# A change to a kernel

A Trainium2 kernel in raw Bass. Each change is traced through the code before it is run; then its result is given, and at the end why.

## The inputs

From the reference program:

~~~python
D_MODEL = 1024
BATCH = 1
SEQ = 512
DEPTH = 2
CHUNK = 64
N_A_LAYERS = DEPTH // 2
N_B_LAYERS = DEPTH - N_A_LAYERS
RWKV_HEAD = 64
RWKV_HEADS = D_MODEL // RWKV_HEAD
DECAY_LORA = 64
A_LORA = 64
GATE_LORA = 160
LNX_EPS = 64e-5
DA_HEAD_DIM = 64
DA_HEADS = D_MODEL // (2 * DA_HEAD_DIM)
DA_V_DIM = 2 * DA_HEAD_DIM
ROPE_DIM = DA_HEAD_DIM // 4
ROPE_THETA = 500000.0
Q_BLOCK = 128
SUBLN_EPS = 1e-5
D_FF = ((8 * D_MODEL + 3 * 256 - 1) // (3 * 256)) * 256
NORM_EPS = 1e-6
MIX_WIDTH = D_MODEL
BRANCH = MIX_WIDTH // 2
GLA_HEADS = 4
GLA_DK = BRANCH // 2 // GLA_HEADS
GLA_DV = BRANCH // GLA_HEADS
GLA_RANK = 16
GLA_TAU = 16.0
GLA_CHUNK = 64
SGU_GROUPS = 4
SGU_CHUNK = 128
SGU_CH = BRANCH // SGU_GROUPS
RET_HEADS = 4
RET_DK = BRANCH // 2 // RET_HEADS
RET_DV = BRANCH // RET_HEADS
RET_CHUNK = 128
ROPE_BASE = 10000.0
POOL_WINDOWS = (2, 4, 8, 16)
POOL_CH = BRANCH // len(POOL_WINDOWS)
DN_ALPHA = (2 * DEPTH) ** 0.25
DN_BETA = (8 * DEPTH) ** -0.25
LN_EPS = 1e-5
def setup_inputs(seed=0):
    out = dict(first_inputs(seed))
    for name, value in second_inputs(seed + 1).items():
        if name != "x":
            out[name + "_2"] = value
    return out
def setup_inputs(seed=0):
    import zlib
    import numpy as np
    out = dict(_drawn_inputs(seed))
    spreads = {}
    factors = {'rw_w1': 3.249,
     'rw_w2': 3.244,
     'rw_lnx_w': 3.751,
     'kv_g': 3.315,
     'k_norm_g': 5.156,
     'da_q_norm_g': 4.976,
     'da_lam_q2': 3.169,
     'da_subln_g': 5.336,
     'l0_b_a_2': 8.0,
     'l0_gla_norm_g_2': 3.67,
     'l0_sgu_ln_g_2': 8.0,
     'l0_sgu_ln_b_2': 31.238,
     'l0_b_s_2': 3.28,
     'l1_ret_norm_g_2': 3.806,
     'l1_pool_scale_2': 8.0,
     'l1_ln_b_2': 2.806}
    for name, (base, spread) in spreads.items():
        noise = np.random.default_rng([zlib.crc32(name.encode()), seed]).standard_normal(out[name].shape)
        drawn = base * np.exp(spread * noise) if base else spread * noise
        out[name] = __import__('jax').numpy.asarray(drawn.astype(out[name].dtype))
    for name, factor in factors.items():
        out[name] = (out[name] * factor).astype(out[name].dtype)
    return out
~~~

## The kernel

This version passes the check below. Parts that the changes do not touch are left out, as marked.

~~~python
from contextlib import ExitStack
import numpy as np
import concourse.bass as bass
from concourse import mybir
F32 = mybir.dt.float32
F32R = mybir.dt.float32r
BF16 = mybir.dt.bfloat16
I32 = mybir.dt.int32
ALU = mybir.AluOpType
ACT = mybir.ActivationFunctionType
AX = mybir.AxisListType
P = 128
# ... lines 13 to 31 left out
CST = {n: i * P for i, n in enumerate(CST_PARTS)}
# ... lines 33 to 37 left out
def host_constants():
    p = np.arange(P)
    same = (p[:, None] // 64) == (p[None, :] // 64)
# ... lines 41 to 76 left out
    for g, w in enumerate(POOL_WINDOWS):
# ... lines 78 to 100 left out
        at = P * HEAD_SLOT[h]
# ... lines 102 to 172 left out
PL = make_plan()
X_LAST = ("a1", "w1", "k", "r", "g1", "v", "o", "gu0", "q", "kv", "ao", "gu1", "ega", "eo", "ogc", "oo")
XV = {n: i for i, n in enumerate(("xa", "xw", "xk", "xr", "xg", "xv", "y", "ffn0", "qin", "kvin", "attn", "ffn1",
# ... lines 176 to 182 left out
    name, at, cnt, ks = PL.steps[s]
# ... lines 184 to 193 left out
        self.before = {}
# ... lines 195 to 199 left out
        self.before[key] = [self.user[b] for b in banks if b in self.user]
# ... lines 201 to 344 left out
    sc(1)
    for i in range(HEADS // 2 * TT):
        if i + 2 < HEADS // 2 * TT:
            sc(i + 2)
        if i and i % TT == 0:
            j.add(("ot", i // TT - 1), 7, "A")
        j.add(("pt", i), 6, "A")
    j.add(("ot", HEADS // 2 - 1), 7, "A")
    j.add(("osq",), 4, "A")
    for k in range(KT):
        j.add(("oinv", k), 5 + k % 2, "D")
    j.step("ao")
    j.add(("rms", 3), 6, "A")
    j.step("gu1")
    j.step("dn1")
    for n in ("eq", "ek", "elr"):
        j.step(n)
    j.add(("za", 0), 4, "D")
    j.add(("za", 1), 5, "D")
    for n in ("ev", "esv", "eu", "egb", "ega"):
        j.step(n)
    for n in range(48):
        for what, i in EVEN_AT.get(n, ()):
            if what == "ks":
                j.add(("gkt", i), 4, "A")
                j.add(("gs", i), (6, 7), "D")
            elif what == "gu":
                j.add((what, i), 5, "D")
            elif what in ("go", "svT"):
                j.add((what, i), 4 if what == "go" else 6 + i % 2, "A")
            elif what in ("smean", "gorb"):
                j.add((what, i), 6 + i % 2, "D")
            elif what in ("srb", "sg"):
                j.add((what, i), 4 + i % 2, "D")
            elif what == "sq" and i == 3:
                j.add(("gosq",), 4, "A")
                j.add(("svar",), 5, "A")
            elif what == "wsT":
                j.add(("wsT",), 6, "D")
    j.step("eo")
    j.add(("lm", 0), 6, "D")
    j.add(("lv", 0), 7, "A")
    for n in ("oq", "ok", "ov", "op", "ogd", "ogc"):
        j.step(n)
    for n in range(48):
        for what, i in ODD_AT.get(n, ()):
            if what == "ks":
                j.add(("rkt", i), 4, "D")
                j.add(("rs", i), (6, 7), "D")
            elif what == "rt":
                j.add((what, i), 4 + i % 2, "D")
            elif what in ("ru", "pool"):
                j.add((what, i), 5, "D")
            elif what == "ro":
                j.add((what, i), 4, "A")
            elif what in ("rmean", "rrb"):
                j.add((what, i), 6 + i % 2, "D")
            elif what == "sq" and i == 3:
                j.add(("rvar",), 4, "A")
    j.step("oo")
    j.add(("lm", 1), 6, "D")
    j.add(("lv", 1), 7, "A")
    for i in range(2):
        for t in range(TT):
            j.add(("out", t, i), 2 + t, "AD"[t % 2])
    return j
NDMA = {"g1": 1, "elr": 1}
def raw_count(n):
    return sum(NDMA.get(PL.slots[q][0], 2) for q in range(n % 2, n + 1, 2))
def regions(n, t):
    name = PL.slots[n][0]
    v = t[:, :].rearrange("p (k c) -> p k c", k=8)
    if name in ("a1", "elr"):
        return [v[:, :, 0:128]]
    if name == "g1":
        return [v[:, :, 0:160]]
    if name == "a2":
        return [t[:, 0:1024]]
    if name == "g2":
        return [t[:, 0:1024], t[96:128, 1024:2048]]
# ... lines 425 to 430 stand in the diff
    with ctx:
        base = (nc.sbuf_base + 31) // 32 * 32
        end = nc.sbuf_usable_end
        top = [base]
        def size(shape, dt):
            n = 2 if dt == BF16 else 4
            for s in shape[1:]:
                n *= s
            return (n + 31) // 32 * 32
        def at(name, shape, dt, offset):
            assert offset + size(shape, dt) <= end, (name, offset + size(shape, dt) - end)
            return nc.alloc_sbuf_tensor_at(name, shape, dt, offset=offset)
        def sb(name, shape, dt=F32):
            r = at(name, shape, dt, top[0])
            top[0] += size(shape, dt)
            return r
        def sem(name):
            return ctx.enter_context(nc.semaphore(name))
        x = sb("x", [P, KT, S])
        xf = sb("xf", [P, 2, S])
        rt = sb("rt", [P, S])
        cst = sb("cst", [P, NCST])
        heads_r = sb("heads_r", [16, D], F32R)
        pv = sb("pv", [P, P + NROWS_B])
        omu = sb("omu", [P, 48])
        oka = sb("oka", [P, KT])
        col = sb("col", [P, 28])
        raw_at = top[0]
        weight_raw = [sb(f"weight_raw{i}", [P, 2048]) for i in range(2)]
        w_at = top[0]
        w_hi = [sb(f"w_hi{i}", [P, 2048], F32R) for i in range(2)]
        w_lo = [sb(f"w_lo{i}", [P, 2048], F32R) for i in range(2)]
        x_at = top[0]
        X_hi = sb("X_hi", [P, KT, S], F32R)
        X_lo = sb("X_lo", [P, KT, S], F32R)
        arena = top[0]
        def here(offset):
            spot = [offset]
            def alloc(name, shape, dt=F32):
                r = at(name, shape, dt, spot[0])
                spot[0] += size(shape, dt)
                return r
            alloc.spot = spot
            return alloc
        a_ = here(arena)
        xtok = a_("xtok", [P, TT, D])
        prow = [a_("prow0", [P, P]), a_("prow1", [NROWS_B, P])]
        heads_f = a_("heads_f", [16, D])
        lamr = a_("lamr", [1, 256])
        lamp = a_("lamp", [1, 128])
        a_ = here(arena)
        h_sb = a_("h_sb", [P, KT, S + 1])
        kf = a_("kf", [P, KT, S])
        raf = here(a_.spot[0])("raf", [P, 2 * KT, S])
        rf = a_("rf", [P, KT, S])
        af = a_("af", [P, KT, S])
        u0 = a_("u0", [P, KT, S])
        vt = here(arena)("vt", [P, TT, D])
        sgf_at = a_.spot[0]
        sgf = a_("sgf", [P, 2, S])
        kn_lo = here(sgf_at)("kn_lo", [16, S], F32R)
        kn_hi = here(sgf_at + size([P, S], F32))("kn_hi", [16, S], F32R)
        keep = a_("keep", [P, S])
        pchunk = a_("pchunk", [P, KT, NCH])
        mid_hi = a_("mid_hi", [P, S], F32R)
        mid_lo = a_("mid_lo", [P, S], F32R)
        midf_at = a_.spot[0]
        midf = a_("midf", [P, S])
        lvl = here(midf_at)("lvl", [P, len(CORE_MASKS), CH])
        xs = here(midf_at + size([P, len(CORE_MASKS), CH], F32))("xs", [P, KT, CH])
        Ti = here(midf_at - 2 * size([P, S], F32))("Ti", [P, 2, 2, 4, CH])
        b_ = here(midf_at - 2 * size([P, S], F32))
        grow = [b_("grow0", [P, S]), b_("grow1", [P, S])]
        mixk = [rt, here(midf_at + size([P, len(CORE_MASKS), CH], F32))("mixk", [P, S])]
        b_ = here(x_at + size([P, KT, S], F32))
        btok = b_("btok", [P, D])
        ktok = b_("ktok", [P, D])
        state = [b_(f"state{i}", [P, KT, CH]) for i in range(2)]
        us = b_("us", [P, 2, KT, CH])
        b_ = here(w_at)
# ... lines 511 to 599 left out
        lo_ready = sem("lo_ready")
# ... lines 601 to 700 left out
        def _(sp):
            def weight_src(n):
# ... lines 703 to 711 left out
                r = weight_raw[n % 2]
# ... lines 713 to 732 left out
            def fill(n):
                if n >= 2:
                    sp.wait_ge(lo_ready, n - 1)
# ... lines 736 to 740 left out
            def fill_ffn(layer):
                n0 = PL.first_slot[f"gu{layer}"]
                src = t["ffn_w_gu"][layer].rearrange("(k p) (g c) -> p k g c", p=P, g=2)
                with sp.Fori(0, FT // 2) as i:
                    for j in range(2):
                        sp.wait_ge(lo_ready, n0 + j - 1 + 2 * i)
                        d3 = wv(weight_raw[(n0 + j) % 2])
                        for g in range(2):
                            sp.dma_start(d3[:, :, P * g:P * g + P],
                                         src[:, :, g, bass.ds(256 * i + 128 * j, 128)]).then_inc(
                                             raw_full[(n0 + j) % 2], 16)
                n0 = PL.first_slot[f"dn{layer}"]
                wd = t["ffn_w_down"][layer].rearrange("(k p) c -> p k c", p=P)
                with sp.Fori(0, 2) as i:
                    for j in range(6):
                        sp.wait_ge(lo_ready, n0 + j - 1 + 6 * i)
                        ks = 8 if j % 3 < 2 else 6
                        for k0, k1 in ((0, 4), (4, ks)):
                            sp.dma_start(wv(weight_raw[(n0 + j) % 2])[:, k0:k1, :],
                                         wd[:, 8 * (j % 3) + k0:8 * (j % 3) + k1,
                                            bass.ds(512 * i + 256 * (j // 3), 256)]
                                         ).then_inc(raw_full[(n0 + j) % 2], 16)
            sp.dma_start(cst[:, :], t["c_main"]).then_inc(cst_in, 16)
            for i in range(4):
                sp.dma_start(xtok[:, :, 256 * i:256 * i + 256],
                             t["x"][0].rearrange("(t p) d -> p t d", p=P)[:, :, 256 * i:256 * i + 256]
                             ).then_inc(x_in[i], 16)
            fill(0)
            fill(1)
            for i, rows in enumerate((ROWS_A, ROWS_B)):
                r = 0
                for name, n in rows:
                    src = t[name]
                    if name in ("k_norm_g", "da_q_norm_g"):
                        src = src if len(src.shape) == 1 else src[0]
                        for half in range(2):
                            sp.dma_start(prow[i][r:r + 1, 64 * half:64 * half + 64],
                                         src.rearrange("(a b) -> a b", a=1)).then_inc(rows_in, 16)
                    else:
                        dims = " ".join("abc"[:len(src.shape)])
                        flat = src.rearrange(f"{dims} -> ({dims})") if len(src.shape) > 1 else src
                        sp.dma_start(prow[i][r:r + n, :], flat.rearrange("(r c) -> r c", c=P)).then_inc(rows_in, 16)
                    r += n
            for i, name in enumerate(("da_lam_q1", "da_lam_k1", "da_lam_q2", "da_lam_k2")):
                sp.dma_start(lamr[0:1, 64 * i:64 * i + 64], t[name]).then_inc(lam_in, 16)
            sp.dma_start(heads_f[:, :], t["c_heads"]).then_inc(heads_in, 16)
            sp.dma_start(keep[:, :], t["c_keep"]).then_inc(keep_in, 16)
            for name in ("k", "r", "g1", "v"):
                fill_product(name)
            sp.wait_ge(mid_l, 2)
            sp.dma_start(lvl[:, :, :], t["c_levels"].rearrange("p (n c) -> p n c", c=CH)).then_inc(lvl_in, 16)
            wait_job(sp, ("Y", NCH - 1))
            fill_product("g2")
            fill_product("o")
            fill_ffn(0)
            fill_product("q")
            wait_product(sp, "dn0")
            sp.dma_start(rope[:, :, :], t["c_rope"].rearrange("p (a s) -> p a s", a=2)).then_inc(rope_in, 16)
            for name in ("kk", "kv", "ao"):
                fill_product(name)
            fill_ffn(1)
            fill_product("eq")
            wait_product(sp, "dn1")
            sp.dma_start(keep_e[:, :], t["c_keep"]).then_inc(small_in, 16)
            sp.dma_start(wa2[:, :], t["l0_w_a2_2"]).then_inc(small_in, 16)
            sp.dma_start(ws[:, :, :], t["l0_w_s_2"].rearrange("g t s -> t g s")).then_inc(small_in, 16)
            sp.dma_start(bsr[0:1, :], t["l0_b_s_2"].rearrange("(a g) t -> a (g t)", a=1)).then_inc(small_in, 16)
            for name in ("ek", "elr", "ev", "esv", "eu", "egb", "ega", "eo"):
                fill_product(name)
            fill_product("oq")
            wait_product(sp, "eo")
            sp.dma_start(posi[:, :], t["positions_2"].to_broadcast([P, S])).then_inc(pos_in, 16)
            sp.dma_start(cret[:, :], t["c_ret"]).then_inc(odd_in, 16)
            sp.dma_start(wpl[:, :, :], t["l1_w_pool_2"].rearrange("g c d -> c g d")).then_inc(odd_in, 16)
            for name in ("ok", "ov", "op", "ogd", "ogc", "oo"):
                fill_product(name)
            for i in range(2):
                for tt in range(TT):
                    c = slice(S * i, S * i + S)
                    wait_job(sp, ("out", tt, i))
                    sp.dma_start(out.rearrange("a (t p) d -> p (a t) d", p=P)[:, tt, c], ost[:, tt, c]
                                 ).then_inc(out_sem, 16)
            sp.wait_ge(out_sem, 16 * 2 * TT)
        @block.gpsimd
        def _(pool):
            seq = [0]
            def link(ins):
                seq[0] += 1
                ins.then_inc(pool_seq, 1)
                pool.wait_ge(pool_seq, seq[0])
# ... lines 831 to 838 stand in the diff
                if len(parts) > 1:
                    pool.wait_ge(lo_ready, n + 1)
            def low_product(name):
                for i in range(sum(1 for q in PL.slots if q[0] == name)):
                    low(PL.first_slot[name] + i)
            def low_ffn(layer):
                n0 = PL.first_slot[f"gu{layer}"]
                with pool.Fori(0, FT // 2) as i:
                    for j in range(2):
                        low(n0 + j, 2 * i)
                n0 = PL.first_slot[f"dn{layer}"]
                with pool.Fori(0, 2) as i:
                    for j in range(6):
                        low(n0 + j, 6 * i)
            for name in ("a1", "a2"):
                low_product(name)
            low(PL.first_slot["k"])
            for i in range(1, 4):
                low(PL.first_slot["k"] + i)
                for k in range(4 * i - 4, min(4 * i, KT)):
                    pool.wait_ge(w_sum, k + 1)
                    pool.tensor_tensor(u0[:, k, :], rf[:, k, :], u0[:, k, :], ALU.subtract).then_inc(w_before, 1)
            for name in ("r", "g1", "v"):
                low_product(name)
            pool.wait_ge(kstep, step_end(PL.first["v"] + 3))
            for i in range(2):
                ins = pool.memset(state[i][:, :, :], 0.0)
            ins.then_inc(zero_ready, 1)
            pool.wait_ge(lvl_in, 16)
            for tt in range(TT):
                wait_job(pool, ("AtX", tt))
                for g in range(2):
                    for slot in range(2):
                        part = TT2[1][:, g, slot, 1, :, :]
                        pool.tensor_tensor(part, part, mask("eye", 4), ALU.add).then_inc(f_ready, 1)
                pool.wait_ge(at_copied, tt + 1)
                for lv in range(2, NLV + 1):
                    if lv >= 3:
                        wait_done(pool, ("G", tt, lv - 2, 1))
                    elif tt:
                        wait_done(pool, ("G", tt - 1, 4, 1))
                    pool.tensor_tensor(whole(Lm[(lv + 1) % 2]), whole(At), mask(f"lv{lv}"),
                                       ALU.mult).then_inc(level_ready, 1)
            low_product("g2")
            low_product("o")
            low_ffn(0)
            for name in ("q", "kk", "kv", "ao"):
                low_product(name)
            low_ffn(1)
            for name in ("eq", "ek", "elr", "ev", "esv", "eu", "egb", "ega"):
                low_product(name)
            wait_product(pool, "egb")
            for g in range(4):
                pool.tensor_tensor(mix[:, 4 + g, :], mix[:, 4 + g, :], egb[:, g, :], ALU.mult).then_inc(gate_p, 1)
            low_product("eo")
            wait_product(pool, "eo")
            pool.memset(opp[:, :, 0:PAD], 0.0).then_inc(pad_p, 1)
            for name in ("oq", "ok", "ov", "op", "ogd"):
                low_product(name)
            pool.wait_ge(pad_p, 1)
            pool.wait_ge(rot_done, 4)
            link(pool.memset(psh[:, :, 0:PAD], 0.0))
            wait_product(pool, "op")
            for g in range(4):
                if g >= 1:
                    pool.wait_ge(win_d, g)
                src = opp[:, g, :]
                for i in range(g + 1):
                    dst = psh[:, i % 2, :]
                    sh = 1 << i
                    ins = pool.tensor_tensor(dst[:, PAD:PAD + S], src[:, PAD:PAD + S],
                                             src[:, PAD - sh:PAD - sh + S], ALU.add)
                    if i < g:
                        link(ins)
                    src = dst
                ins.then_inc(win_p, 1)
                if g in (1, 3):
                    low(PL.first_slot["ogc"] + g // 2)
            low_product("oo")
        @block.scalar
        def _(act):
            seq = [0]
            def link(ins):
                seq[0] += 1
                ins.then_inc(act_seq, 1)
                act.wait_ge(act_seq, seq[0])
# ... lines 925 to 938 left out
            def high(n, raw_dyn=0, k_dyn=0):
# ... lines 940 to 942 left out
                for r, h in zip(regions(n, weight_raw[n % 2]), regions(n, w_hi[n % 2])):
# ... lines 944 to 994 left out
            def plain_last(name, dst, then=None, func=ACT.Copy, tokens=False, parts=None):
                for i in range(PL.count[name]):
# ... lines 997 to 1000 left out
                    for k in range(KT if parts is not None else 0):
                        parts(8 * i + k)
# ... lines 1003 to 1297 left out
            link(ins)
            link(act.activation(gw[:, 0:2, :], gw[:, 0:2, :], ACT.Exp, scale=-1.0))
# ... lines 1300 to 1344 left out
            for p_, (name, dst, func) in enumerate((("eu", mix[:, 4:8, :], ACT.Gelu_apprx_tanh),
                                                    ("egb", egb, ACT.Silu), ("ega", ega, ACT.Silu))):
                plain_last(name, dst, func=func, parts=lambda n: even_part(16 * p_ + n))
# ... lines 1348 to 1376 left out
            for p_, (name, dst, func) in enumerate((("op", opp[:, :, PAD:PAD + S], ACT.Copy),
                                                    ("ogd", ogd, ACT.Silu), ("ogc", ogc, ACT.Silu))):
                plain_last(name, dst, func=func, parts=lambda n: odd_part(16 * p_ + n))
# ... lines 1380 to 1390 left out
        def _(dve):
            seq = [0]
            def link(ins):
                seq[0] += 1
                ins.then_inc(dve_seq, 1)
                dve.wait_ge(dve_seq, seq[0])
            def x_low1(v, k, src=None):
                dve.wait_ge(xhi_ready, xready(v, k))
                f = src[:, k, :] if src is not None else xf[:, (8 * v + k) % 2, :]
                dve.tensor_tensor(X_lo[:, k, :], f, X_hi[:, k, :].bitcast(F32), ALU.subtract).then_inc(xlo_ready, 1)
# ... lines 1401 to 1434 left out
            def ffn(layer):
                s0 = PL.first[f"gu{layer}"]
                with dve.Fori(0, FT // 2) as i:
                    for j in range(2):
# ... lines 1439 to 1447 left out
                        dve.tensor_tensor(hb_lo[:, h1, :], xf[:, j:j + 1, :], hb_hi[:, h1, :].bitcast(F32),
                                          ALU.subtract).then_inc(ff_lo, 1)
# ... lines 1450 to 1460 left out
            def layer_norm(n):
# ... lines 1462 to 1472 left out
                for k in range(KT):
                    dve.tensor_tensor(x[:, k, :], x[:, k, :], rt[:, :], ALU.subtract).then_inc(ln_c, 1)
                wait_job(dve, ("lv", n))
                link(dve.reciprocal(rt[:, :], rt[:, :]))
# ... lines 1477 to 1483 left out
            def head_inverse(key, count, hi, lo):
# ... lines 1485 to 1487 left out
                dve.tensor_tensor(lo[:, :], rt[0:16, :], hi[:, :].bitcast(F32), ALU.subtract).then_inc(kn_l, 1)
# ... lines 1489 to 1492 left out
            link(dve.tensor_scalar(omu[:, :], pv[:, PV["rw_mu"]:PV["rw_mu"] + 48], -1.0, 1.0, ALU.mult, ALU.add))
            link(dve.tensor_scalar(oka[:, :], pv[:, PV["rw_k_a"]:PV["rw_k_a"] + KT], -1.0, 1.0, ALU.mult, ALU.add))
            dve.wait_ge(lam_in, 64)
            l4 = lamr[0:1, :].rearrange("p (a b c) -> p a b c", a=2, b=2)
            link(dve.tensor_tensor(lamp[0:1, :].rearrange("p (a c) -> p a c", a=2), l4[:, :, 0, :], l4[:, :, 1, :],
# ... lines 1498 to 1505 left out
            def mixed(v, mu):
                def produce(k, f):
                    if v == 2:
                        link(dve.tensor_scalar(f, h_sb[:, k, 1:S + 1], omu[:, 8 * mu + k:8 * mu + k + 1], None,
# ... lines 1510 to 1515 left out
            def mid_low(n, rows):
                dve.wait_ge(mid_h, n)
                dve.tensor_tensor(mid_lo[rows, :], midf[rows, :], mid_hi[rows, :].bitcast(F32),
                                  ALU.subtract).then_inc(mid_l, 1)
# ... lines 1520 to 1571 left out
            link(dve.tensor_scalar(kn, kn, 1e-12, None, ALU.max))
            dve.reciprocal(kn, kn).then_inc(kn_f, 1)
            dve.wait_ge(kn_h, 1)
            dve.tensor_tensor(kn_lo[:, :], kn, kn_hi[:, :].bitcast(F32), ALU.subtract).then_inc(kn_l, 1)
# ... lines 1576 to 1646 left out
            dve.tensor_tensor(sg_lo[:, 0, :], sgf[:, 0, :], sg_hi[:, 0, :].bitcast(F32), ALU.subtract)
            dve.tensor_tensor(sg_lo[96:128, 1, :], sgf[96:128, 1, :], sg_hi[96:128, 1, :].bitcast(F32), ALU.subtract)
            dve.tensor_tensor(bon_lo[:, :], rt[0:16, :], bon_hi[:, :].bitcast(F32), ALU.subtract).then_inc(sg_l, 1)
            for k in range(KT):
                key = ("gmean", k)
                wait_done(dve, key)
                dve.tensor_tensor(rf[:, k, :], rf[:, k, :], bank(job_banks(key)[0]),
                                  ALU.subtract).then_inc(job_d, 1)
# ... lines 1655 to 1657 left out
            dve.tensor_tensor(gn_lo[:, :], rn, gn_hi[:, :].bitcast(F32), ALU.subtract).then_inc(kn_l, 1)
            v = XV["y"]
            for k in range(KT):
# ... lines 1661 to 1671 left out
                link(dve.tensor_tensor(pt8[:, 2 + k % 2, :], pt8[:, 2 + k % 2, :], pt8[:, 4 + k % 2, :], ALU.add))
# ... lines 1673 to 1689 left out
            link(dve.tensor_tensor(col[:, 2:3], col[:, 1:2], col[:, 0:1], ALU.subtract))
            dve.tensor_scalar(col[:, 3:4], col[:, 2:3], -LAM_INIT, None, ALU.add)
            link(dve.tensor_scalar(col[:, 12:13], pcol("da_subln_g"), 1.0 - LAM_INIT, None, ALU.mult))
# ... lines 1693 to 1706 left out
            def att_part(n_, w, src, g, n):
                for what, k in ATT_AT.get(n, ()):
                    key = (what, w, k)
                    if what == "inv":
# ... lines 1711 to 1713 left out
                        dve.tensor_tensor(n_lo[:, :], rth[:, :], n_hi[:, :].bitcast(F32),
                                          ALU.subtract).then_inc(kn_l, 1)
# ... lines 1716 to 1723 left out
            def rotate(n_, src, key, k):
                link(dve.tensor_tensor(tq2[:, 0, :], src[:, k, :], rope[:, 0, :], ALU.mult))
# ... lines 1726 to 1738 left out
            for i in range(-2, n_i):
                if i >= 0:
# ... lines 1741 to 1743 left out
                    link(dve.reciprocal(col[:, 16 + q:18 + q], col[:, 16 + q:18 + q]))
                    dve.tensor_scalar(Pb[:, q, 0:N], Pb[:, q, 0:N], col[:, 16 + q:17 + q], None, ALU.mult)
                    link(dve.tensor_tensor(col[:, 17 + q:18 + q], col[:, 17 + q:18 + q], col[:, 3:4], ALU.mult))
# ... lines 1747 to 1749 left out
                if i + 2 < n_i:
# ... lines 1751 to 1754 left out
                    link(dve.memset(psum[0:64, b:b + 2, N - CH:N], -1e30))
                    link(dve.tensor_reduce(col[:, 14:16], psum[:, b:b + 2, 0:N], AX.X, ALU.max))
# ... lines 1757 to 1776 left out
            for m in range(2):
# ... lines 1778 to 1783 left out
                link(dve.tensor_tensor(gw[:, 2 + m, :], gw[:, 2 + m, :], gw[:, m, :], ALU.subtract))
# ... lines 1785 to 1793 left out
            def even_part(n):
                for what, i in EVEN_AT.get(n, ()):
# ... lines 1796 to 1821 left out
                    elif what == "smean":
                        dve.tensor_tensor(esv[:, i, :], esv[:, i, :], ps, ALU.subtract).then_inc(job_d, 1)
                    elif what == "inv":
# ... lines 1825 to 1828 left out
                        dve.tensor_tensor(en_lo[:, :], root, en_hi[:, :].bitcast(F32), ALU.subtract).then_inc(kn_l, 1)
# ... lines 1830 to 1859 left out
            link(dve.tensor_copy(orw[:, 0, :], posi[:, :]))
            link(dve.tensor_scalar(orw[:, 0, :], orw[:, 0, :], cst[:, C_INVF:C_INVF + 1], None, ALU.mult))
            link(dve.tensor_scalar(orw[:, 1, :], orw[:, 0, :], 1.0 / (2.0 * np.pi), None, ALU.mult))
            link(dve.tensor_scalar(orw[:, 1, :], orw[:, 1, :], ROUND, None, ALU.add))
            link(dve.tensor_scalar(orw[:, 1, :], orw[:, 1, :], -ROUND, None, ALU.add))
            for part in TWO_PI:
                link(dve.scalar_tensor_tensor(out=orw[:, 0, :], in0=orw[:, 1, :], scalar=-part, in1=orw[:, 0, :],
# ... lines 1867 to 1869 left out
            link(dve.tensor_tensor(csn[:, 0, :], csn[:, 0, :], csn[:, 0, :], ALU.mult))
            link(dve.tensor_scalar(csn[:, 0, :], csn[:, 0, :], -2.0, 1.0, ALU.mult, ALU.add))
# ... lines 1872 to 1874 left out
            def odd_part(n):
                for what, i in ODD_AT.get(n, ()):
# ... lines 1877 to 1880 left out
                    if what == "rt":
                        dve.tensor_tensor(orw[:, 1, :], ps, csn[:, 1, :], ALU.mult).then_inc(job_d, 1)
                        link(dve.tensor_tensor(orw[:, 0, :], oqk[:, i, :], csn[:, 0, :], ALU.mult))
                        ins = dve.tensor_tensor(oqk[:, i, :], orw[:, 0, :], orw[:, 1, :], ALU.add)
                        if i < 2:
                            link(ins)
# ... lines 1887 to 1918 left out
                    elif what == "win":
# ... lines 1920 to 1922 left out
                        dve.scalar_tensor_tensor(out=omix[:, 4 + i, 16:S], in0=src[:, 16:S], scalar=1.0 / w,
                                                 in1=opp[:, i, PAD + 16:PAD + S], op0=ALU.mult, op1=ALU.subtract)
                        if i:
                            dve.wait_ge(win_d, i)
                        link(dve.tensor_tensor(pool16[:, :], src[:, 0:16],
                                               cst[:, C_CNT + 16 * i:C_CNT + 16 * i + 16], ALU.mult))
                        dve.tensor_tensor(omix[:, 4 + i, 0:16], pool16[:, :], opp[:, i, PAD:PAD + 16],
                                          ALU.subtract).then_inc(win_d, 1)
# ... lines 1931 to 1934 left out
                    elif what == "rmean":
                        dve.tensor_tensor(omix[:, i, :], omix[:, i, :], ps, ALU.subtract).then_inc(job_d, 1)
# ... lines 1937 to 1957 left out
        def _(pe):
# ... lines 1959 to 1972 left out
            def features(s, v=None, xh=None, xl=None, m_count=2, cols=None, dyn=0, check=True,
                         tile_ready=None, parts=None):
# ... lines 1975 to 1979 left out
                for k in range(ks):
                    if parts is not None:
                        parts(k)
                    n = at + k // 8
                    if k % 8 == 0:
                        pe.wait_ge(lo_ready, n + 1 + dyn)
# ... lines 1986 to 1989 left out
                    whi, wlo = wv(w_hi[n % 2]), wv(w_lo[n % 2])
# ... lines 1991 to 2007 left out
            def tokens(s, v=None, parts=None):
# ... lines 2009 to 2011 left out
                pe.wait_ge(lo_ready, at + 1)
                whi, wlo = wv(w_hi[at % 2]), wv(w_lo[at % 2])
                for k in range(ks):
                    if parts is not None:
                        parts(k)
# ... lines 2017 to 2052 left out
            def beside(name, i):
                def part(k):
# ... lines 2055 to 2070 left out
                return part
            features(PL.first["a1"], XV["xa"], m_count=1)
            features(PL.first["w1"], XV["xw"], m_count=1)
            for name, rows, n in (("a2", slice(64, 128), 1), ("w2", slice(0, 64), 2)):
                for i in range(4):
# ... lines 2076 to 2078 left out
                    if i == 0:
                        pe.wait_ge(lo_ready, at + 1)
                        pe.wait_ge(mid_l, n)
                    for m in range(2):
                        c = slice(P * (2 * i + m), P * (2 * i + m) + P)
                        ins = three(bank(step_banks(s)[m]), (w_hi[at % 2][rows, c], w_lo[at % 2][rows, c]),
                                    (mid_hi[rows, :], mid_lo[rows, :]), True, True)
                    ins.then_inc(kstep, 1)
            for name in ("k", "r"):
                for i in range(4):
                    features(PL.first[name] + i, XV["x" + name] if i == 0 else None, parts=beside(name, i))
# ... lines 2090 to 2262 left out
            for k in range(KT):
# ... lines 2264 to 2271 left out
                if k % 2 == 0:
# ... lines 2273 to 2275 left out
                    pe.wait_ge(lo_ready, at + 1)
                    for m in range(2):
                        c = slice(P * (k + m), P * (k + m) + P)
                        c2 = slice(1024 + P * (k + m), 1024 + P * (k + m) + P)
                        three(bank(step_banks(s)[m]), (w_hi[at % 2][:, c], w_lo[at % 2][:, c]),
                              (sg_hi[:, 0, :], sg_lo[:, 0, :]), True, False)
                        ins = three(bank(step_banks(s)[m]), (w_hi[at % 2][96:128, c2], w_lo[at % 2][96:128, c2]),
# ... lines 2283 to 2319 left out
            for i in range(4):
                features(PL.first["kk"] + i, XV["kvin"] if i == 0 else None,
                         parts=lambda k: att_part("q", aq, 8 * i + k))
            for i in range(4):
                tokens(PL.first["kv"] + i, parts=lambda k: att_part("k", ak, 8 * i + k))
# ... lines 2325 to 2410 left out
            def even_part(n):
                for what, i in EVEN_AT.get(n, ()):
# ... lines 2413 to 2425 left out
                    elif what == "sq":
# ... lines 2427 to 2429 left out
                        for q, key in enumerate((("gosq",), ("svar",))):
# ... lines 2431 to 2461 left out
            for i in range(6):
                name = EVEN_BESIDE[i // 2]
                features(PL.first[name] + i % 2, parts=lambda k: even_part(8 * i + k))
# ... lines 2465 to 2531 left out
            for i in range(6):
                name = ODD_BESIDE[i // 2]
                features(PL.first[name] + i % 2, parts=lambda k: odd_part(8 * i + k))
# ... lines 2535 to 2552 left out
def kernel(**inputs):
# ... lines 2554 to 2559 left out
    for name in _INS:
        a = _np.ascontiguousarray(inputs[name])
        arrays[f"in_{name}"] = a
        t[name] = nc.dram_tensor(f"in_{name}", a.shape, _mybir.dt.from_np(a.dtype), kind="ExternalInput").ap()
    for name, a in host_constants().items():
        arrays[name] = a
        t[name] = nc.dram_tensor(name, a.shape, _mybir.dt.from_np(a.dtype), kind="ExternalInput").ap()
# ... lines 2567 to 2569 left out
~~~

## The check

Each version is built for the chip and then run in the instruction-level simulator with its race detector on. The run must end, and the outputs must be finite and agree with the reference within bounds. A version can fail by a data race, a semaphore race, a deadlock, NaN or inf, wrong values, a read of memory that it has not written, or a refusal by the build. The simulator fills memory that was never written with NaN and refuses most reads of bytes that still belong to an earlier tile.

## Change 1, to the kernel above

~~~diff
--- before.py
+++ after.py
@@ -425,6 +425,10 @@
     if name in ("dn0", "dn1") and PL.slots[n][1] % 3 == 2:
         return [v[:, 0:6, :]]
     return [t[:, :]]
+def pieces(r):
+    if len(r.shape) == 3:
+        return [r[:, k:k + 1, :] for k in range(r.shape[1])]
+    return [r[:, c:c + 256] for c in range(0, r.shape[1], 256)]
 def build(nc, t, out):
     JB = make_jobs()
     ctx = ExitStack()
@@ -831,8 +835,9 @@
             def low(n, dyn=0):
                 pool.wait_ge(hi_ready, n + 1 + dyn)
                 parts = list(zip(regions(n, weight_raw[n % 2]), regions(n, w_hi[n % 2]), regions(n, w_lo[n % 2])))
-                for i, (r, h, l) in enumerate(parts):
-                    ins = pool.tensor_tensor(l, r, h.bitcast(F32), ALU.subtract)
+                for i, part in enumerate(parts):
+                    for r, h, l in zip(*(pieces(q) for q in part)):
+                        ins = pool.tensor_tensor(l, r, h.bitcast(F32), ALU.subtract)
                     if i < len(parts) - 1:
                         link(ins)
                 ins.then_inc(lo_ready, 1)
~~~

### Trace

1. Hunk 1 adds `pieces(r)`: a 3-D region is cut along dim 1 into `[.., 1, ..]` views, and a 2-D region into 256-column views. Hunk 2 alters Pool's `low`: one subtract per region becomes one per piece over `weight_raw[n % 2]`, `w_hi[n % 2]` and `w_lo[n % 2]`. `link(ins)` and `ins.then_inc(lo_ready, 1)` stay, now attached to the last piece of each region. No allocation, PSUM bank or semaphore is added.

2. Shapes from `regions`. Default `t[:, :]` is [128, 2048]: c = 0, 256, ..., 1792, eight pieces. `a2` is [128, 1024]: four. `g2` gives [128, 1024] and [32, 1024]: four and four. `a1` and `elr` are [128, 8, 128]: k = 0..7, eight pieces of [128, 1, 128]. `g1` gives eight of [128, 1, 160]. A `dn` slot with index % 3 == 2 gives [128, 6, 256]: six pieces.

3. Is any column missed or cut short? 2048 = 8 × 256 and 1024 = 4 × 256 leave no remainder, and the 3-D cut runs to `r.shape[1]`. All three regions of a part come from the same `regions(n, ...)` layout, so `zip` pairs equal lists. The union of the pieces equals the old single write.

4. Are the operands legal? Each piece keeps dim 0 whole, so g2's second region still starts at partition 96 in every operand. `r[:, k:k + 1, :]` slices a view as `wv(weight_raw[...])[:, k0:k1, :]` already does. `h.bitcast(F32)` now acts on a sliced view, the form DVE uses in `X_hi[:, k, :].bitcast(F32)`. Piece offsets are 1024-byte multiples, so fp32 alignment holds; all operands are SBUF, which GpSimd may access.

5. Which `ins` carries the increment? For one region, the inner loop leaves `ins` at its last piece; `i < len(parts) - 1` is false, then `ins.then_inc(lo_ready, 1)` fires once. For g2, i = 0 ends on columns 768:1024, and `link(ins)` increments `pool_seq` and waits; i = 1 ends on 1792:2048 and gets `lo_ready`. So n = 0 still raises `lo_ready` to 1, and a slot n to n + 1. The added pieces carry no increment, so thresholds `n + 1 + dyn` and `lo_ready, n - 1` are still exact, both on the first trip and inside `low_ffn`'s `Fori`.

6. Can `lo_ready` rise while pieces 0..6 are unfinished? PE reads all of `w_lo` after `pe.wait_ge(lo_ready, n + 1 + dyn)`, and SP refills raw after `sp.wait_ge(lo_ready, n - 1)`. The Trainium skill's PSUM page says the GpSimd queue is strict FIFO, yet its GPSIMD page warns that consecutive Pool instructions are no barrier between the Q7 cores. That warning concerns a core reading another core's partitions. Here every piece of a region spans the same partitions, so each core serves all of its pieces in sequence. The last piece completes only when all eight cores report their writes drained, and a core gets there after its own earlier pieces.

7. Does the g2 pair break that argument, since the second region uses only partitions 96–127? Cores 0–5 have no share in its pieces. Their work on the first region is covered by `link(ins)` on piece 768:1024: all cores must report on it, and `pool.wait_ge(pool_seq, seq[0])` holds Pool before the second region. The four later pieces share cores 6 and 7, and the last carries the increment. The closing `pool.wait_ge(lo_ready, n + 1)` is unchanged.

8. Do pieces depend on one another? Piece k writes columns of `w_lo` and reads raw and `w_hi` at those same columns. No piece reads another's output, so no wait between neighbours is owed. A similar pattern stands in `state`: two full memsets, `zero_ready` only on the second.

9. Is every piece ordered after its producers and w_lo's old readers? `pool.wait_ge(hi_ready, n + 1 + dyn)` precedes piece 0, and Pool issues in order, so the same wait guards every piece. The Act lines that raise `hi_ready` are left out, but they are untouched.

10. Might the extra instructions deadlock Pool? They add no waits; a full 8-deep queue only delays issue, and each queued piece has its inputs ready.

11. Subtraction is elementwise, so values are the same bit for bit. The riskiest access is PE's read of an early piece of `w_lo` behind an increment on the last piece; the shared partition range and `ins.then_inc(lo_ready, 1)` on the final piece close it. No fault ranks; the forecast is a pass, with residual doubt over how the race detector credits unsignalled Pool pieces.

Verdict before the run: it passes the check (chance of passing: 87 in 100).

### Result

The version passed the check. It also gave the right result on a Trainium2 chip.

## Why change 1 passed

A near version failed with a data race:

~~~text
RaceCondition: Serialization hazard (Pool instruction with Q7 core 6 reading SBUF partitions 96-111 then Pool instruction with Q7 core 0 reading SBUF partitions 96-111): the earlier instruction is Pool instruction #167 and engine Pool is only synchronized with Pool instructions through #163 when the current instruction issues; two Q7 cores both reading, or both writing, the same 16 SBUF partitions at the same time can corrupt data and hang the Pool engine (seen on trn2 hardware). Make the Pool engine wait for the earlier instruction's completion before it issues the current one.
Earlier instruction:
[cut]
~~~

From that version to this one:

~~~diff
--- before.py
+++ after.py
@@ -426,12 +426,8 @@
         return [v[:, 0:6, :]]
     return [t[:, :]]
-def pieces(n, t):
-    out = []
-    for r in regions(n, t):
-        if len(r.shape) == 3:
-            out += [r[:, k:k + 1, :] for k in range(r.shape[1])]
-        else:
-            out += [r[:, c:c + 256] for c in range(0, r.shape[1], 256)]
-    return out
+def pieces(r):
+    if len(r.shape) == 3:
+        return [r[:, k:k + 1, :] for k in range(r.shape[1])]
+    return [r[:, c:c + 256] for c in range(0, r.shape[1], 256)]
 def build(nc, t, out):
     JB = make_jobs()
@@ -839,8 +835,13 @@
             def low(n, dyn=0):
                 pool.wait_ge(hi_ready, n + 1 + dyn)
-                parts = list(zip(pieces(n, weight_raw[n % 2]), pieces(n, w_hi[n % 2]), pieces(n, w_lo[n % 2])))
-                for r, h, l in parts:
-                    ins = pool.tensor_tensor(l, r, h.bitcast(F32), ALU.subtract)
+                parts = list(zip(regions(n, weight_raw[n % 2]), regions(n, w_hi[n % 2]), regions(n, w_lo[n % 2])))
+                for i, part in enumerate(parts):
+                    for r, h, l in zip(*(pieces(q) for q in part)):
+                        ins = pool.tensor_tensor(l, r, h.bitcast(F32), ALU.subtract)
+                    if i < len(parts) - 1:
+                        link(ins)
                 ins.then_inc(lo_ready, 1)
+                if len(parts) > 1:
+                    pool.wait_ge(lo_ready, n + 1)
             def low_product(name):
                 for i in range(sum(1 for q in PL.slots if q[0] == name)):
~~~

The weak spot is slot g2, the only one with two regions: `t[:, 0:1024]` starts at partition 0, `t[96:128, 1024:2048]` at 96. Pool's cores are counted from the operand's start partition, so partitions 96-111 belong to core 6 in the first region and to core 0 in the second. By the message's rule, two cores both reading, or both writing, the same 16 partitions at once is a hazard.

`link(ins)`, on the first region's last piece (columns 768:1024), increments `pool_seq` and waits. Every core has then finished its earlier pieces before the second region issues. Within one region each core keeps the same partitions, so its pieces need no wait between them.

The near version flattened both regions into one list and had no `link`. Its message reports core 6, then core 0, reading 96-111, with Pool synchronized only through #163 while the earlier instruction is #167. The pair is likely the last piece of region one and a piece of region two.

The closing `pool.wait_ge(lo_ready, n + 1)`, also missing there, guards the way back to the next slot's start-0 pieces. That half alone is not run. Both waits already stood in the kernel before change 1.

The trace in hindsight. Step 7 decided it: it found the two regions and `pool.wait_ge(pool_seq, seq[0])` between them. Its core map is false. "Cores 0–5 have no share" should be cores 2 to 7, and "The four later pieces share cores 6 and 7" should be cores 0 and 1, counted from start 96. So it missed why the wait is needed: a change of owner, core 6 to core 0.

Step 8 is false across the boundary: "no wait between neighbours is owed" rests on data dependence alone, while two cores on the same partitions need a wait even when both only read. The closing `lo_ready` wait was named without its purpose.

Step 9 leans on left-out Act lines, and says so. The pass settles step 11's doubt about the detector and unsignalled pieces.

To carry over. When Pool work is split into more instructions, map the cores from each operand's start partition, and check that a completion wait stands wherever consecutive Pool instructions touch the same partitions from different starts, in both directions and for reads too.
